# A change to a kernel

A Trainium2 kernel in raw Bass. Each change is traced through the code before it is run; then its result is given, and at the end why.

## The inputs

From the reference program:

~~~python
D_MODEL = 1024
BATCH = 1
SEQ = 512
DEPTH = 1
EPS = 1e-6
GLA_HEADS = 4
GLA_DK = 64
GLA_DV = 128
GLA_GATE_RANK = 16
GLA_TAU = 16.0
GLA_CHUNK = 64
DSA_HEADS = 8
DSA_Q_RANK = 256
DSA_KV_RANK = 128
DSA_HEAD_DIM = 64
DSA_V_DIM = 64
IDX_HEADS = 8
IDX_DIM = 32
DSA_TOPK_MAX = 256
Q_BLOCK = 128
MLSTM_HEADS = 4
MLSTM_DQK = 64
MLSTM_DV = 128
MLSTM_CONV = 4
MLSTM_CHUNK = 64
N_EXPERTS = 64
TOP_K = 6
N_GROUPS = 8
TOPK_GROUPS = 4
EXPERT_FF = 256
SHARED_FF = 256
ROUTED_SCALE = 2.5
TOKEN_BLOCK = 128
GLA_QK = GLA_HEADS * GLA_DK
GLA_V = GLA_HEADS * GLA_DV
DSA_V = DSA_HEADS * DSA_V_DIM
MLSTM_QK = MLSTM_HEADS * MLSTM_DQK
MLSTM_V = MLSTM_HEADS * MLSTM_DV
IN_SIZES = (GLA_QK, GLA_QK, GLA_V, GLA_V, GLA_GATE_RANK,
            DSA_Q_RANK, DSA_KV_RANK, IDX_DIM, IDX_HEADS,
            MLSTM_QK, MLSTM_QK, MLSTM_V, MLSTM_HEADS, MLSTM_HEADS, MLSTM_V,
            3 * D_MODEL)
N_IN = sum(IN_SIZES)
kernel_name = 'hybrid_gla_dsa_mlstm_moe'
~~~

The reference program's inputs, by name, type and shape:

~~~text
x: float32 [1, 512, 1024]
c: float32 [1, 1024]
ada_w: float32 [1, 1024, 6144]
ada_b: float32 [1, 6144]
norm_mix: float32 [1, 1024]
norm_ffn: float32 [1, 1024]
w_in: float32 [1, 1024, 6592]
gla_w_a2: float32 [1, 16, 256]
gla_b_a: float32 [1, 256]
gla_norm: float32 [1, 512]
dsa_norm_q: float32 [1, 256]
dsa_norm_kv: float32 [1, 128]
dsa_w_uq: float32 [1, 256, 8, 64]
dsa_w_uk: float32 [1, 128, 8, 64]
dsa_w_uv: float32 [1, 128, 8, 64]
dsa_w_qi: float32 [1, 256, 8, 32]
mlstm_conv: float32 [1, 4, 512]
mlstm_b_i: float32 [1, 4]
mlstm_b_f: float32 [1, 4]
mlstm_norm: float32 [1, 512]
w_up_a: float32 [1, 512, 1024]
w_up_b: float32 [1, 512, 1024]
w_up_c: float32 [1, 512, 1024]
w_o: float32 [1, 1024, 1024]
router_w: float32 [1, 1024, 64]
router_bias: float32 [1, 64]
exp_w_gate: float32 [1, 64, 1024, 256]
exp_w_up: float32 [1, 64, 1024, 256]
exp_w_down: float32 [1, 64, 256, 1024]
sh_w_gate: float32 [1, 1024, 256]
sh_w_up: float32 [1, 1024, 256]
sh_w_down: float32 [1, 256, 1024]
norm_final: float32 [1024]
~~~

## The kernel

This version passes the check below. Parts that the changes do not touch are left out, as marked.

~~~python
from contextlib import ExitStack
import numpy as np
import concourse.bass as bass
from concourse import mybir
F32 = mybir.dt.float32
F32R = mybir.dt.float32r
I32 = mybir.dt.int32
U32 = mybir.dt.uint32
ALU = mybir.AluOpType
ACT = mybir.ActivationFunctionType
AX = mybir.AxisListType.X
P = 128
# ... lines 13 to 17 left out
IN_SIZES = dict(qa=256, ka=256, va=512, ga=512, a_lr=16, cq=256, ckv=128, k_idx=32, w_idx=8,
                qc=256, kc=256, vc=512, ic=4, fc=4, oc=512, gates=3072)
# ... lines 20 to 24 left out
def tile_cols(i, n=P):
    return slice(i * n, (i + 1) * n)
def merge_steps():
    return [(m, b) for m in range(0, 8, 2) for b in range(3)]
def wo_order():
# ... lines 30 to 46 stand in the diff
    out += [(f"mb{c}", "mb_ready", c + 1) for c in range(3)]
# ... lines 48 to 66 stand in the diff
    for n in range(-1, 8):
        if n < 7:
# ... lines 69 to 89 left out
def hybrid_kernel(nc, a, out):
# ... lines 91 to 102 left out
    with ctx:
        sems = {}
        def sem(name):
            if name not in sems:
                sems[name] = ctx.enter_context(nc.semaphore(name))
            return sems[name]
        def sb(name, shape, dt=F32):
            return ctx.enter_context(nc.sbuf_tensor(name, shape, dt))
        def sb_two(name, shape):
            with nc.sbuf_tensor(name, shape, F32) as plain:
                pass
            parts = sb(name + "_parts", shape, F32R)
# ... lines 115 to 120 left out
        RING = 3
        ring, ringp = sb_two("ring", [P, 2 * RING, 2048])
# ... lines 123 to 128 stand in the diff
        negc = sb("negc", [P, P])
        small = sb("small", [P, T])
        prow = sb("prow", [53, P])
        par = sb("par", [P, 53])
        stat = sb("stat", [P, 16])
        epsc = sb("epsc", [P, 1])
        cs = sb("cs", [P, 8])
        c_in = sb("c_in", [P, 8])
        mod1 = sb("mod1", [P, 16])
        modcol = sb("modcol", [P, 32])
        bif = sb("bif", [4, 2])
        iota = sb("iota", [P, P])
        iota_e = iota[:, 0:E]
        wcol = sb("wcol", [P, TT, 8])
# ... lines 143 to 171 left out
        sga = ra.take(4, T)
# ... lines 173 to 268 left out
        rbias = sb("rbias", [P, E])
        wk = sb("wk", [P, TT, 8])
        slotf, sloti = sb("slotf", [P, TOPK]), sb("sloti", [P, 3, TOPK], I32)
        placef = sb("placef", [P, 2, TOPK])
        row1 = sb("row1", [P, TT, TOPK])
        LISTS = UNITS + 2
        toks, rows_y, absent = (sb(n, [P, LISTS], I32) for n in ("toks", "rows_y", "absent"))
# ... lines 276 to 278 left out
        ucolf = sb("ucolf", [E, 1])
        ucmp = sb("ucmp", [E, 96])
        uexp = sb("uexp", [1, 96], I32)
        npair = sb("npair", [1, 1], I32)
        npf = sb("npf", [1, 64])
        npg = sb("npg", [1, 1])
        iota_u = iota[0:E, 0:96]
        tok_of = [sb(f"tok_of{b}", [P, 1], I32) for b in range(2)]
        row_of = [sb(f"row_of{b}", [P, 1], I32) for b in range(2)]
        eall = sb("eall", [P, TT, 8])
# ... lines 289 to 303 left out
        def load(name, parts, last, split=True):
            n = len(loads)
            loads.append((name, [(slot_view(n, off, *shape), src) for off, shape, src in parts], last))
            if split:
                splits.append(name)
        def load_cols(name, c, last, n=256):
            load(name, [(0, (8, n), w_in[:, :, c:c + n])], last)
# ... lines 311 to 325 stand in the diff
            load_cols(f"w_vc{q}", COL["vc"] + 256 * q, f"vc{q}3")
        for q in range(2):
            load_cols(f"w_oc{q}", COL["oc"] + 256 * q, f"oc{2 * q + 1}")
        load_cols("w_cl0", COL["cq"], "cl1")
        load_cols("w_cl1", COL["ckv"], "cl2", 128)
        for c in range(3, 8):
            load_cond(c)
# ... lines 333 to 339 left out
        load("w_rt", [(0, (8, E), a["router_w"][0].rearrange("(p j) e -> p j e", j=8))], "rt3", split=False)
        load("w_shg", [(0, (8, 256), a["sh_w_gate"][0].rearrange("(p j) f -> p j f", j=8))], "sg1", split=False)
        load("w_shu", [(0, (8, 256), a["sh_w_up"][0].rearrange("(p j) f -> p j f", j=8))], "su1", split=False)
        load("w_shd", [(0, (2, D), a["sh_w_down"][0].rearrange("(p m) n -> p m n", m=2))], "sd31", split=False)
# ... lines 344 to 349 left out
        def loaded(eng, name):
            s, v = landed[name]
            eng.wait_ge(sem(f"ring_loaded{s}"), v)
        def ring_view(name, off, *shape):
            return slot_view(load_at[name], off, *shape)
# ... lines 355 to 362 left out
        def done(eng, name):
            n = number[name]
            eng.wait_ge(sem("products_done"), n + 1)
            return bank[n % BANKS]
        wsm = r0.take(8, P)
        cond0 = [r0.take(T) for _ in range(2)]
        h32 = [r0.take(T) for _ in range(2)]
        adaw = [r0.take(8, 512) for _ in range(3)]
# ... lines 371 to 373 left out
        cond = [*condA, *condC, qlT[:, 0, :], qlT[:, 1, :]]
        wki, wki_lo = sb_two("wki", [P, 8, 32])
        wki_hi = sb("wki_hi", [P, 8, 32], F32R)
# ... lines 377 to 384 left out
        def _(sp):
# ... lines 386 to 409 left out
            const(wki[:, :, :], w_in[:, :, COL["k_idx"]:COL["k_idx"] + 32])
# ... lines 411 to 417 stand in the diff
                if n >= RING:
# ... lines 419 to 424 left out
                    sp.dma_start(dst, src).then_inc(sem(f"ring_loaded{n % RING}"), 16)
# ... lines 426 to 432 stand in the diff
                    sp.dma_start(w_uv, a["dsa_w_uv"][0].rearrange("c h d -> c (h d)")).then_inc(sem("extra_loaded"), 16)
                    sp.dma_start(w_qi, a["dsa_w_qi"][0].rearrange("(k p) h d -> p k (h d)", p=P)).then_inc(sem("extra_loaded"), 16)
                if name == "wg1":
                    sp.wait_ge(sem("oTB_ready"), 4)
                    sp.dma_start(nffn, a["norm_ffn"].to_broadcast([P, D])).then_inc(sem("extra_loaded"), 16)
                    sp.dma_start(modB, a["ada_b"][0:1, 2048:6144].to_broadcast([P, 4096]).rearrange("p (a b) -> p a b", a=4)
# ... lines 439 to 449 left out
            sp.dma_start(nfin, a["norm_final"].rearrange("(o d) -> o d", o=1).to_broadcast([P, D])).then_inc(sem("extra_loaded"), 16)
# ... lines 451 to 497 left out
        def _(pool):
            g = nc.gpsimd
            chain = [0]
            def link(ins):
                chain[0] += 1
                ins.then_inc(sem("pool_chain"), 1)
                pool.wait_ge(sem("pool_chain"), chain[0])
            g.memset(wsm, 0.0).then_inc(sem("cleared"), 1)
            g.memset(epsc[:], EPS)
            link(g.memset(ident[:], 0.0))
# ... lines 508 to 513 stand in the diff
                                 pattern=[[1, P]], channel_multiplier=-1))
            link(g.memset(future[:], 1))
# ... lines 516 to 522 left out
            link(g.iota(level_mask[:, 1, :], pattern=[[0, P]], base=0, channel_multiplier=1))
            link(g.memset(resets, 1.0))
# ... lines 525 to 552 stand in the diff
            g.memset(ones4, 1.0)
# ... lines 554 to 567 stand in the diff
                g.memset(row_of[b][:, :], T * TOPK)
                ins = g.memset(xg[b], 0.0)
# ... lines 570 to 610 left out
        def _(pe):
            mm = nc.tensor.matmul
            nxt = [0]
            def begin(name):
                n = nxt[0]
                assert products[n][0] == name, (products[n][0], name)
                nxt[0] += 1
                if n >= BANKS:
                    _, s, v = products[n - BANKS]
                    pe.wait_ge(sem(s), v)
                return bank[n % BANKS]
            def end(ins):
                ins.then_inc(sem("products_done"), 1)
            pe.wait_ge(sem("cleared"), CONSTS_READY)
            pe.wait_ge(sem("consts_loaded"), NCONST[0])
            b = begin("params")
# ... lines 627 to 637 stand in the diff
                b = begin(f"xT{j}")
                for i in range(TT):
                    ins = nc.tensor.transpose(b[:, tile_cols(i)], xn[:, i, tile_cols(j)], ident[:, :])
                end(ins)
            def triple(out, n, weights, tokens, weights_left=True, name=None):
                if name:
                    split_wait(pe, name, "hi_split")
                for j in range(n):
                    for k in range(2):
                        w, t = weights(j)[0], tokens(j)[k]
                        mm(out, w if weights_left else t, t if weights_left else w, start=(j == 0 and k == 0), stop=False)
                if name:
                    split_wait(pe, name, "lo_split")
                for j in range(n):
                    w, t = weights(j)[1], tokens(j)[0]
                    ins = mm(out, w if weights_left else t, t if weights_left else w, start=False, stop=(j == n - 1))
                end(ins)
            def project(name, piece, m, hi=None, lo=None):
                b = begin(name)
                if piece:
                    n = size_of(piece) // 8
                    hi, lo = hi_view(piece, 8, n), lo_view(piece, 8, n)
                def tokens(j):
                    if name == "small":
                        pe.wait_ge(sem("hT_lo_ready"), j + 1)
                    return hT_hi[:, j, :], hT_lo[:, j, :]
                triple(b[:, :], 8, lambda j: (hi[:, j, tile_cols(m)], lo[:, j, tile_cols(m)]), tokens, name=piece)
            def project_rows(name, piece, i):
                b = begin(name)
                hi, lo = hi_view(piece, 8, 256), lo_view(piece, 8, 256)
                triple(b[:, 0:256], 8, lambda j: (hi[:, j, :], lo[:, j, :]),
                       lambda j: (hT_hi[:, j, tile_cols(i)], hT_lo[:, j, tile_cols(i)]), False, piece)
            pe.wait_ge(sem("few_lo_ready"), 1)
            project("small", None, 0, wsm_hi, wsm_lo)
            pe.wait_ge(sem("small_ready"), 1)
            for f in range(2):
                b = begin(f"la{f}")
                end(mm(b[:, :], w_a2[:, tile_cols(f)], small[0:16, :], start=True, stop=True))
            for f in range(2):
                project(f"qa{f}", "w_qa", f)
            for f in range(2):
                project(f"ka{f}", "w_ka", f)
# ... lines 680 to 685 stand in the diff
                b = begin(f"kd{f}")
                for i in range(TT):
                    ins = nc.tensor.transpose(b[:, tile_cols(i)], kd[:, f, tile_cols(i)], ident[:, :])
# ... lines 689 to 691 left out
            for i in range(3):
                for f in range(2):
                    b = begin(f"st{i}{f}")
                    end(mm(b[:, 0:256], kdr[:, i, f, :], va[:, i, 256 * f:256 * f + 256], start=True, stop=True))
            for l in range(8):
# ... lines 697 to 701 left out
                for g in range(4):
                    p0, tp = 64 * (g // 2), g % 2
                    b = begin(f"scA{l}{g}")
                    for ii in range(2):
                        for f in range(2):
                            t = tile_cols(2 * tp + ii)
# ... lines 708 to 715 stand in the diff
                if h < 4:
                    b = begin(f"oA{h}")
                    for i in range(TT):
                        if i:
                            mm(b[:, tile_cols(i)], state[:, i - 1, h // 2, :], qcz[h % 2][:, h // 2, tile_cols(i)],
                               start=True, stop=False)
                        ins = mm(b[:, tile_cols(i)], va[:, i, tile_cols(h)], S[:, h % 2, i, h // 2, :],
                                 start=(i == 0), stop=True)
                    end(ins)
                if h:
                    pe.wait_ge(sem("squares_ready"), h)
                    b = begin(f"msA{h - 1}")
                    end(mm(b[:, :], ones[:, :], sqA, start=True, stop=True))
            for c in range(3):
                column_sums(f"mb{c}", 4 + c, cond[c])
            for f in range(4):
                project(f"qk{f}", f"w_qkc{f // 2}", f % 2)
            pe.wait_ge(sem("scans_ready"), 1)
            b = begin("uT")
            for i in range(TT):
                ins = nc.tensor.transpose(b[:, 4 * i:4 * i + 4], g4[3][:, tile_cols(i)], ident[0:4, 0:4])
# ... lines 737 to 740 left out
            for m in range(4):
                project(f"oc{m}", f"w_oc{m // 2}", m % 2)
# ... lines 743 to 745 left out
            def mean_square(h):
                pe.wait_ge(sem("squares_ready"), h + 5)
                b = begin(f"msC{h}")
                end(mm(b[:, :], ones[:, :], sqC, start=True, stop=True))
            for h in range(4):
                p0, f = 64 * (h % 2), h // 2
                b = begin(f"bm{h}")
                end(mm(b[:, :], sel4[:, h, :], g4[4], start=True, stop=True))
                b = begin(f"bt{h}")
                end(mm(b[:, :], sel4[:, h, :], g4[5], start=True, stop=True))
                for j in range(TT):
                    b = begin(f"scC{h}{j}")
                    end(mm(b[:, P * j:T], qkc[p0:p0 + 64, 2 + f, tile_cols(j)], qkc[p0:p0 + 64, f, P * j:T],
# ... lines 759 to 766 left out
                else:
                    project(f"cl{h - 1}", f"w_cl{(h - 1) // 2}", (h - 1) % 2)
                b = begin(f"num{h}")
                for j in range(TT):
                    pe.wait_ge(sem("SW_ready"), 4 * h + j + 1)
                    ins = mm(b[:, P * j:T], vc[:, j, tile_cols(h)], SW[:, j, P * j:T], start=(j == 0), stop=(j == 3))
                end(ins)
                b = begin(f"den{h}")
                for j in range(TT):
# ... lines 776 to 781 stand in the diff
                ins = mm(b[:, :], ones[:, :], sqB[:, k, :], start=(k == 0), stop=(k == 1))
# ... lines 783 to 788 stand in the diff
                ins = nc.tensor.transpose(b[:, 8 * i:8 * i + 8], wi0[:, tile_cols(i)], ident[0:8, 0:8])
            end(ins)
            pe.wait_ge(sem("extra_loaded"), 64)
            b = begin("uk")
            for m in range(4):
                ins = nc.tensor.transpose(b[:, tile_cols(m)], w_uk[:, tile_cols(m)], ident[:, :])
# ... lines 795 to 797 left out
            for i in range(TT):
                ins = nc.tensor.transpose(b[:, tile_cols(i)], cn[:, 2, tile_cols(i)], ident[:, :])
            end(ins)
            for m in range(2):
                b = begin(f"qi{m}")
                for k in range(2):
                    ins = mm(b[:, :], w_qi[:, k, tile_cols(m)], cn[:, k, :], start=(k == 0), stop=(k == 1))
# ... lines 805 to 807 left out
            for i in range(1, TT):
                for h in range(8):
                    p0 = 32 * (h % 4)
# ... lines 811 to 816 stand in the diff
                    ins = mm(b[:, :], w_uq[:, k, tile_cols(m)], cn[:, k, :], start=(k == 0), stop=(k == 1))
                end(ins)
            for c in range(3, 8):
                column_sums(f"mb{c}", 4 + c, cond[c])
            pe.wait_ge(sem("ukT_ready"), 1)
            for h in range(8):
# ... lines 823 to 825 left out
                end(mm(b[:, :], ukT[p0:p0 + 64, h // 2, :], qTb[p0:p0 + 64, h // 2, :], start=True, stop=True))
            npt = 0
            for n in range(-1, 8):
                if n < 7:
                    i, g = divmod(n + 1, 2)
                    for h in range(4 * g, 4 * g + 4):
                        pe.wait_ge(sem("ql_ready"), h + 1)
                        b = begin(f"lg{i}{h}")
                        end(mm(b[:, 0:P * (i + 1)], qlT[:, h, tile_cols(i)], cn[:, 2, 0:P * (i + 1)],
# ... lines 835 to 839 left out
                for j in range(i + 1):
                    b = begin(f"pt{i}{g}{j}")
                    for h in range(4):
                        ins = nc.tensor.transpose(b[:, tile_cols(h)], Pn[:, 4 * g + h, tile_cols(j)], ident[:, :])
                    end(ins)
                b = begin(f"ol{i}{g}")
                for j in range(i + 1):
                    npt += 1
                    pe.wait_ge(sem("PT_ready"), npt)
                    ins = mm(b[:, :], ckr[:, j, :], PT[:, j, :], start=(j == 0), stop=(j == i))
                end(ins)
            pe.wait_ge(sem("ol_ready"), 8)
            for m in range(4):
                b = begin(f"ob{m}")
                for q in range(2):
                    h = 2 * m + q
                    ins = mm(b[64 * q:64 * q + 64, :], w_uv[:, 64 * h:64 * h + 64], olT[:, h, :], start=True, stop=True)
                end(ins)
            for n, (m, br) in enumerate(merge_steps()):
                for r in range(2):
                    project(f"gate{m + r}{br}", f"wg{n}", r)
                hi, lo = hi_view(f"wu{n}", 4, 256), lo_view(f"wu{n}", 4, 256)
                pe.wait_ge(sem("oT_lo_ready"), br + 1)
                for r in range(2):
                    b = begin(f"up{m + r}{br}")
                    triple(b[:, :], 4, lambda j: (hi[:, j, tile_cols(r)], lo[:, j, tile_cols(r)]),
# ... lines 866 to 971 left out
            def down(u, b):
# ... lines 973 to 978 left out
                for n in range(2):
                    terms = [(t[b][:, m, :], w[:, m, 512 * n:512 * n + 512]) for m in range(2)
                             for t, w in ((ae_hi, hi), (ae_lo, hi), (ae_hi, lo))]
                    for q, (s_, w) in enumerate(terms):
                        ins = mm(bank[4 + n][:, :], s_, w, start=(q == 0), stop=(q == 5))
# ... lines 984 to 1006 left out
        def _(act):
            A = nc.scalar.activation
            chain = [0]
            def link(ins):
                chain[0] += 1
                ins.then_inc(sem("act_chain"), 1)
                act.wait_ge(sem("act_chain"), chain[0])
            act.wait_ge(sem("cleared"), CONSTS_READY)
            act.wait_ge(sem("consts_loaded"), NCONST[0])
            A(cs[:, :], c_in[:, :], ACT.Silu).then_inc(sem("cs_ready"), 1)
            act.wait_ge(sem("x_loaded"), 16)
            for i in range(TT):
# ... lines 1019 to 1033 stand in the diff
                b = done(act, f"xT{j}")
                if j >= 2:
# ... lines 1036 to 1041 left out
            A(small[:, :], b[:, :], ACT.Copy).then_inc(sem("small_ready"), 1)
# ... lines 1043 to 1047 left out
            for f in range(2):
                b = done(act, f"qa{f}")
                A(qT[:, f, :], b[:, :], ACT.Copy, scale=0.125).then_inc(sem("qa_ready"), 1)
            split_hi("w_va1")
            act.wait_ge(sem("cum_ready"), 1)
            A(ecum, cum, ACT.Exp).then_inc(sem("ecum_ready"), 1)
            act.wait_ge(sem("kdarg_ready"), 1)
            A(decay, arg[0], ACT.Exp).then_inc(sem("kdE_ready"), 1)
# ... lines 1056 to 1061 stand in the diff
                    act.wait_ge(sem("level_ready"), l)
# ... lines 1063 to 1073 stand in the diff
                if h < 4:
                    b = done(act, f"oA{h}")
                    if h:
# ... lines 1077 to 1079 left out
                        A(rsA[(h - 1) % 2], b1[:, :], ACT.Sqrt, scale=1.0 / P,
                          bias=epsc[:, 0:1]).then_inc(sem("root_ready"), 1)
                    A(sqA, b[:, :], ACT.Square).then_inc(sem("squares_ready"), 1)
                else:
                    b = done(act, "msA3")
                    act.wait_ge(sem("oA_read"), 2)
                    A(rsA[1], b[:, :], ACT.Sqrt, scale=1.0 / P, bias=epsc[:, 0:1]).then_inc(sem("root_ready"), 1)
# ... lines 1087 to 1091 left out
            split_hi("w_vc0")
            split_hi("w_vc1")
            for f in range(4):
                act.wait_ge(sem("conv_ready"), f + 1)
                A(qkc[:, f, :], qkc[:, f, :], ACT.Silu).then_inc(sem("qkc_ready"), 1)
            split_hi("w_oc0")
            split_hi("w_oc1")
            for m in range(4):
                b = done(act, f"oc{m}")
                A(soc[:, m, :], b[:, :], ACT.Sigmoid).then_inc(sem("outgate_ready"), 1)
            A(wki_hi[:, :, :], wki[:, :, :], ACT.Copy).then_inc(sem("few_hi_ready"), 1)
            split_hi("w_cl0")
            def root_c(h):
# ... lines 1105 to 1107 left out
                A(rsC, b[:, :], ACT.Sqrt, scale=1.0 / P, bias=epsc[:, 0:1]).then_inc(sem("root_ready"), 1)
            for h in range(4):
# ... lines 1110 to 1125 left out
                if h == 0:
                    split_hi("w_cl1")
                    b = done(act, "kidx")
                    for q in range(4):
                        ins = A(kidxT[32 * q:32 * q + 32, :], b[0:32, :], ACT.Copy)
# ... lines 1131 to 1142 stand in the diff
                b = done(act, f"qi{m}")
                A(qiT[:, m, :], b[:, :], ACT.Copy, scale=float(32 ** -0.5)).then_inc(sem("qi_ready"), 1)
            for i in range(1, TT):
                for h in range(8):
                    n = 8 * (i - 1) + h
                    b = done(act, f"ix{i}{h}")
# ... lines 1149 to 1154 stand in the diff
            for h in range(8):
                b = done(act, f"ql{h}")
                A(qlT[:, h, :], b[:, :], ACT.Copy, scale=0.125).then_inc(sem("ql_ready"), 1)
            for n in range(-1, 8):
                for k in range(4):
# ... lines 1160 to 1168 left out
                    if n >= 0 and k <= i:
# ... lines 1170 to 1172 left out
                        A(PT[:, k, :], b[:, :], ACT.Copy).then_inc(sem("PT_ready"), 1)
                if n == 4:
                    split_hi("wg0")
                    split_hi("wu0")
            for m in range(4):
                b = done(act, f"ob{m}")
                A(oT[1][:, m, :], b[:, :], ACT.Copy).then_inc(sem("oTB_ready"), 1)
            act.wait_ge(sem("oTB_ready"), 4)
            for br in range(3):
                A(oT_hi[br], oT[br][:, :, :], ACT.Copy).then_inc(sem("oT_hi_ready"), 1)
            for n, (m, br) in enumerate(merge_steps()):
                names = (f"wg{n + 1}", f"wu{n + 1}") if n < 11 else ("wo0", "wo1")
                split_hi(names[0])
# ... lines 1186 to 1190 left out
                split_hi(names[1])
                if br == 2:
                    for r in range(2):
                        act.wait_ge(sem("mT_ready"), m + r + 1)
                        A(mT_hi[:, m + r, :], mT[:, m + r, :], ACT.Copy).then_inc(sem("mT_hi_ready"), 1)
            split_hi("wo2")
            split_hi("wo3")
# ... lines 1198 to 1201 left out
            for j in range(8):
                b = done(act, f"hT2{j}")
                A(hT[:, j, :], b[:, :], ACT.Copy).then_inc(sem("h2T_ready"), 1)
# ... lines 1205 to 1207 left out
            for m in range(2):
                b = done(act, f"sg{m}")
                A(sgS[m], b[:, :], ACT.Silu).then_inc(sem("sg_ready"), 1)
            act.wait_ge(sem("table_ready"), 1)
            more = act.value_load(npair[0:1, 0:1], min_val=1, max_val=UNITS // 2 - 1)
            def weights_hi(n, c, k):
                act.wait_ge(sem(f"w_loaded{c}{k}"), n)
                A(w_hi[c][k], w_raw[c][k], ACT.Copy).then_inc(sem("gu_hi_ready" if k < 2 else "down_hi_ready"), 1)
            def turned(v, c):
                for half in range(2):
                    act.wait_ge(sem("turned"), 2 * v + half + 1)
                    A(xe_hi[c][:, 512 * half:512 * half + 512], bank[half][:, :], ACT.Copy).then_inc(sem("xe_hi_ready"), 1)
            def gated(v, c):
                act.wait_ge(sem("gu_used"), 2 * v + 2)
                A(sge[c], bank[2 + c][:, 0:FF], ACT.Silu).then_inc(sem("sge_ready"), 1)
# ... lines 1223 to 1226 left out
            def store_y(u, b, stored):
                act.wait_ge(sem(f"y_stored{b}"), stored)
                for n in range(2):
# ... lines 1230 to 1233 left out
                    A(ys[b][:, 512 * n:512 * n + 512], bank[4 + n][:, :], ACT.Copy).then_inc(sem("y_read"), 1)
# ... lines 1235 to 1259 left out
            def first_choice(i):
# ... lines 1261 to 1263 left out
                A(routed[i % 2], yk[i % 2][:, 0, :], ACT.Copy, scale=wk[:, i, 0:1]).then_inc(sem("first_ready"), 1)
# ... lines 1265 to 1272 left out
        def _(dve):
            v = nc.vector
            chain = [0]
            def link(ins):
                chain[0] += 1
                ins.then_inc(sem("dve_chain"), 1)
                dve.wait_ge(sem("dve_chain"), chain[0])
# ... lines 1280 to 1290 left out
            b = done(dve, "params")
            v.tensor_copy(par[:, :], b[:, 0:53]).then_inc(sem("params_ready"), 1)
# ... lines 1293 to 1314 stand in the diff
            def split_lo(name):
                n = size_of(name)
# ... lines 1317 to 1328 stand in the diff
                v.tensor_tensor(mod1[:, d0:d0 + 4], b[:, 0:4], par[:, 8 + 4 * c:12 + 4 * c], ALU.add
                                ).then_inc(sem("mc_ready"), 1)
            dve.wait_ge(sem("mc_ready"), 4)
# ... lines 1332 to 1340 left out
            split_lo("w_qa")
            split_lo("w_ka")
# ... lines 1343 to 1360 left out
            split_lo("w_va0")
            split_lo("w_va1")
            c8 = cum.rearrange("p f (i t) -> p (f i) t", t=P)
            a8 = arg[0].rearrange("p f (i t) -> p (f i) t", t=P)
            v.tensor_tensor(a8, c8[:, :, P - 1:P].to_broadcast([P, 8, P]), c8, ALU.subtract).then_inc(sem("kdarg_ready"), 1)
# ... lines 1366 to 1378 left out
            def level_arg(l):
# ... lines 1380 to 1382 left out
                ref = cv[:, :, h - 1:h].to_broadcast([P, 1024 // (2 * h), h])
# ... lines 1384 to 1387 left out
            def level_mul(l):
                h = (P // 2) >> l
                dve.wait_ge(sem("E_ready"), l + 1)
                if l >= 2:
                    dve.wait_ge(sem("products_done"), number[f"scA{l - 2}3"] + 1)
                def halves(t):
                    return t.rearrange("p f t -> p (f t)").rearrange("p (n b) -> p n b", b=2 * h)
                v.tensor_tensor(halves(kE[l % 2])[:, :, 0:h], halves(kT)[:, :, 0:h], halves(decay)[:, :, 0:h], ALU.mult)
                v.tensor_tensor(halves(qE[l % 2])[:, :, h:2 * h], halves(qT)[:, :, h:2 * h],
                                halves(decay)[:, :, h:2 * h], ALU.mult).then_inc(sem("level_ready"), 1)
            def level_merge(l):
                m = level_mask[:, l:l + 1, :].to_broadcast([P, 4, P])
                for g in range(4):
                    b = done(dve, f"scA{l}{g}")
                    if l:
                        dve.wait_ge(sem("intra_done"), 4 * (l - 1) + g + 1)
                    tp = g % 2
                    v.copy_predicated(S[:, g // 2, 2 * tp:2 * tp + 2, :, :].rearrange("p i f t -> p (i f) t"), m,
                                      b[:, :].rearrange("p (n t) -> p n t", t=P)).then_inc(sem("intra_done"), 1)
            level_arg(0)
            for i in range(3):
                for f in range(2):
                    b = done(dve, f"st{i}{f}")
                    for p in range(2):
                        r = slice(64 * p, 64 * p + 64)
                        if i == 0:
                            ins = v.tensor_copy(state[r, i, f, :], b[r, tile_cols(p)])
                        else:
                            ins = v.scalar_tensor_tensor(out=state[r, i, f, :], in0=state[r, i - 1, f, :],
                                                         scalar=ecum[r, f, P * i + P - 1:P * i + P],
                                                         in1=b[r, tile_cols(p)], op0=ALU.mult, op1=ALU.add)
                    ins.then_inc(sem("state_ready"), 1)
                dve.wait_ge(sem("state_ready"), 2 * i + 2)
            for l in range(7):
                level_mul(l)
                if l < 6:
# ... lines 1424 to 1436 stand in the diff
                    dve.wait_ge(sem("oTA_ready"), h)
# ... lines 1438 to 1442 left out
                v.tensor_tensor(oT[0][:, h, :], hA, sga[:, h, :], ALU.mult).then_inc(sem("oTA_ready"), 1)
# ... lines 1444 to 1459 left out
            for f in range(4):
# ... lines 1461 to 1471 left out
                if f >= 2:
                    split_lo(f"w_vc{f - 2}")
            b = done(dve, "uT")
            v.tensor_copy(ucol, b[:, 0:16].rearrange("p (i h) -> p i h", i=TT)).then_inc(sem("u_ready"), 1)
            for q in range(2):
# ... lines 1477 to 1479 left out
                split_lo(f"w_oc{q}")
# ... lines 1481 to 1483 left out
            split_lo("w_cl0")
# ... lines 1485 to 1487 left out
            def finish_c(h):
                dve.wait_ge(sem("root_ready"), h + 5)
# ... lines 1490 to 1496 stand in the diff
                def arg_c(j):
# ... lines 1498 to 1527 left out
                if h == 0:
                    split_lo("w_cl1")
# ... lines 1530 to 1540 left out
            for n in range(2):
                dve.wait_ge(sem("root_ready"), n + 9)
# ... lines 1543 to 1551 left out
            for i in range(1, TT):
                N = P * (i + 1)
                for h in range(8):
                    n = 8 * (i - 1) + h
                    dve.wait_ge(sem("relu_ready"), n + 1)
# ... lines 1557 to 1867 left out
~~~

## The check

Each version is built for the chip and then run in the instruction-level simulator with its race detector on. The run must end, and the outputs must be finite and agree with the reference within bounds. A version can fail by a data race, a semaphore race, a deadlock, NaN or inf, wrong values, a read of memory that it has not written, or a refusal by the build. The simulator fills memory that was never written with NaN and refuses most reads of bytes that still belong to an earlier tile.

## Change 1, to the kernel above

~~~diff
--- before.py
+++ after.py
@@ -30,17 +30,22 @@
     return [(i, q) for q in range(2) for i in range(4)] + [(i, q) for i in range(4) for q in (2, 3)]
 def product_order():
     out = [("params", "params_ready", 1)]
-    out += [(f"mc{c}", "mc_ready", c + 1) for c in range(4)]
+    for c in range(4):
+        out += [(f"pa{c}", "cond_ready", c + 1), (f"mc{c}", "mc_ready", c + 1)]
     out += [(f"xT{j}", "hT_ready", j + 1) for j in range(8)]
     out += [("small", "small_ready", 1)]
     out += [(f"la{f}", "z_ready", f + 1) for f in range(2)]
     out += [(f"qa{f}", "qa_ready", f + 1) for f in range(2)]
     out += [(f"ka{f}", "ka_ready", f + 1) for f in range(2)]
     out += [(f"va{q}{i}", "v_ready", 4 * q + i + 1) for q in range(2) for i in range(4)]
+    out += [("pb0", "cond_ready", 5)]
     out += [(f"kd{f}", "kdr_ready", f + 1) for f in range(2)]
     out += [(f"st{i}{f}", "state_ready", 2 * i + f + 1) for i in range(3) for f in range(2)]
-    out += [(f"scA{l}{g}", "intra_done", 4 * l + g + 1) for l in range(8) for g in range(4)]
-    out += [(f"ga{m}", "outgate_ready", m + 1) for m in range(4)]
+    for l in range(8):
+        out += [(f"scA{l}{g}", "intra_done", 4 * l + g + 1) for g in range(4)]
+        out += [("pb1", "cond_ready", 6)] if l == 1 else []
+        out += [(f"ga{l - 2}", "outgate_ready", l - 1)] if l in range(2, 6) else []
+        out += [("pb2", "cond_ready", 7)] if l == 6 else []
     for h in range(5):
         out += [(f"oA{h}", "oA_read", h + 1)] if h < 4 else []
         out += [(f"msA{h - 1}", "root_ready", h)] if h >= 1 else []
@@ -48,19 +53,21 @@
     out += [(f"qk{f}", "qk_ready", f + 1) for f in range(4)]
     out += [("uT", "u_ready", 1)]
     out += [(f"vc{q}{i}", "v_ready", 4 * q + i + 9) for q in range(2) for i in range(4)]
-    out += [(f"oc{m}", "outgate_ready", m + 5) for m in range(4)]
+    out += [(f"oc{m}", "outgate_ready", m + 6) for m in range(4)]
     for h in range(4):
         out += [(f"bm{h}", "SW_ready", 4 * h + 4), (f"bt{h}", "floor_ready", h + 1)]
         out += [(f"scC{h}{j}", "SW_ready", 4 * h + j + 1) for j in range(4)]
         out += [(f"msC{h - 1}", "root_ready", h + 4)] if h else []
         out += [(f"cl{h - 1}", "craw_ready", h) if h else ("kidx", "kidx_ready", 1)]
         out += [(f"num{h}", "hC_ready", h + 1), (f"den{h}", "den_read", h + 1)]
-    out += [("msC3", "root_ready", 8)]
-    out += [("msq", "root_ready", 9), ("mskv", "root_ready", 10)]
+    out += [("msC3", "root_ready", 8), ("pb3", "cond_ready", 8)]
+    out += [("msq", "root_ready", 9), ("mskv", "root_ready", 10), ("pb4", "cond_ready", 9)]
     out += [("wi", "wcol_ready", 1), ("uk", "ukT_ready", 1)]
     out += [("ckr", "ckr_ready", 1)]
     out += [(f"qi{m}", "qi_ready", m + 1) for m in range(2)]
-    out += [(f"ix{i}{h}", "relu_ready", 8 * (i - 1) + h + 1) for i in range(1, 4) for h in range(8)]
+    for i in range(1, 4):
+        out += [(f"ix{i}{h}", "relu_ready", 8 * (i - 1) + h + 1) for h in range(8)]
+        out += [(f"pb{4 + i}", "cond_ready", 9 + i)]
     out += [(f"q{m}", "q_ready", m + 1) for m in range(4)]
     out += [(f"mb{c}", "mb_ready", c + 1) for c in range(3, 8)]
     out += [(f"ql{h}", "ql_ready", h + 1) for h in range(8)]
@@ -123,6 +130,7 @@
         arena, arenap = sb_two("arena", [P, 22528])
         ident = sb("ident", [P, P])
         ones = sb("ones", [P, P])
+        groups = sb("groups", [P, P])
         causal = sb("causal", [P, P])
         before = sb("before", [P, P])
         future = sb("future", [P, P], I32)
@@ -311,15 +319,16 @@
         def load_cond(c):
             for h in range(2):
                 load(f"adr{c}{h}", [(0, (4, 512), ada[:, 4 * h:4 * h + 4, 2048 + 512 * c:2560 + 512 * c])],
-                     ("further_ready", 1 + 2 * c + h), split=False)
+                     f"pb{c}", split=False)
         load_cols("w_qa", COL["qa"], "qa1")
         load_cols("w_ka", COL["ka"], "ka1")
         for q in range(2):
             load_cols(f"w_va{q}", COL["va"] + 256 * q, f"va{q}3")
-        for c in range(3):
-            load_cond(c)
+        load_cond(0)
+        load_cond(1)
         for q in range(2):
             load_cols(f"w_ga{q}", COL["ga"] + 256 * q, f"ga{2 * q + 1}")
+        load_cond(2)
         for q in range(2):
             load_cols(f"w_qkc{q}", COL["qc"] + 256 * q, f"qk{2 * q + 1}")
         for q in range(2):
@@ -411,7 +420,7 @@
             const(rbias[:, :], a["router_bias"].to_broadcast([P, E]))
             for c in range(4):
                 if c == 3:
-                    done(sp, "mc0")
+                    done(sp, "pa0")
                 sp.dma_start(adaw[c % 3], ada[:, :, 512 * c:512 * c + 512]).then_inc(sem(f"ada_loaded{c % 3}"), 16)
             def ring_load(n):
                 name, parts, last = loads[n]
@@ -426,7 +435,7 @@
             n = 0
             while n < len(loads):
                 name = loads[n][0]
-                if name == "adr60":
+                if name == "adr50":
                     sp.wait_ge(sem("oTC_ready"), 4)
                     sp.dma_start(w_uq, a["dsa_w_uq"][0].rearrange("(k p) h d -> p k (h d)", p=P)).then_inc(sem("extra_loaded"), 16)
                     sp.dma_start(w_uk, a["dsa_w_uk"][0].rearrange("c h d -> c (h d)")).then_inc(sem("extra_loaded"), 16)
@@ -508,6 +517,9 @@
             link(g.affine_select(out=ident[:], in_=ident[:], compare_op=ALU.not_equal, fill=1.0, base=0,
                                  pattern=[[-1, P]], channel_multiplier=1))
             link(g.memset(ones[:], 1.0))
+            link(g.memset(groups[:], 0.0))
+            for q in range(4):
+                link(g.memset(groups[32 * q:32 * q + 1], 1.0))
             link(g.affine_select(out=causal[:], in_=ones[:], compare_op=ALU.is_ge, fill=0.0, base=0,
                                  pattern=[[1, P]], channel_multiplier=-1))
             link(g.affine_select(out=before[:], in_=ones[:], compare_op=ALU.is_gt, fill=0.0, base=0,
@@ -525,28 +537,11 @@
             link(g.memset(resets.rearrange("p (i t) -> p i t", i=TT)[:, :, 0:1], 0.0))
             link(g.memset(stat[:], 0.0))
             pool.sem_inc(sem("cleared"), 1)
-            def further_condition(c):
-                for h in range(2):
-                    loaded(pool, f"adr{c}{h}")
-                    w = ring_view(f"adr{c}{h}", 0, 4, 512)
-                    weights = cs[:, 4 * h:4 * h + 4].rearrange("p (j o) -> p j o", o=1).to_broadcast([P, 4, 512])
-                    link(g.tensor_tensor(w, w, weights, ALU.mult))
-                    link(g.tensor_tensor(w[:, 0:2, :], w[:, 0:2, :], w[:, 2:4, :], ALU.add))
-                    if h == 0:
-                        ins = g.tensor_tensor(cond[c], w[:, 0, :], w[:, 1, :], ALU.add)
-                    else:
-                        link(g.tensor_tensor(w[:, 0, :], w[:, 0, :], w[:, 1, :], ALU.add))
-                        ins = g.tensor_tensor(cond[c], cond[c], w[:, 0, :], ALU.add)
-                    ins.then_inc(sem("further_ready"), 1)
-                    pool.wait_ge(sem("further_ready"), 2 * c + h + 1)
             pool.wait_ge(sem("hT_ready"), 8)
             pool.wait_ge(sem("small_ready"), 1)
             for t in (qE[0], qE[1], kE[0], kE[1], qcz[0], qcz[1], S):
                 ins = g.memset(t, 0.0)
             ins.then_inc(sem("cleared"), 1)
-            pool.wait_ge(sem("cs_ready"), 1)
-            for c in range(3):
-                further_condition(c)
             pool.wait_ge(sem("oTA_ready"), 4)
             pool.wait_ge(sem("mb_ready"), 3)
             g.memset(raw, 0.0)
@@ -554,14 +549,10 @@
             link(g.memset(sel4, 0.0))
             g.affine_select(out=sel4, in_=sel4, compare_op=ALU.not_equal, fill=1.0, base=0,
                             pattern=[[-1, 4], [0, P]], channel_multiplier=1).then_inc(sem("cleared"), 1)
-            for c in range(3, 6):
-                further_condition(c)
             pool.wait_ge(sem("oTC_ready"), 4)
             g.iota(distv, pattern=[[1, 896]], base=-384, channel_multiplier=-1,
                    allow_small_or_imprecise_dtypes=True)
             g.memset(Dm, NEG_MASK).then_inc(sem("cleared"), 1)
-            for c in range(6, 8):
-                further_condition(c)
             pool.wait_ge(sem("x2_ready"), 4)
             pool.wait_ge(sem("lists_ready"), 1)
             for b in range(2):
@@ -627,11 +618,28 @@
             end(nc.tensor.transpose(b[:, 0:53], prow[0:53, :], ident[0:53, 0:53]))
             def column_sums(name, c, sums):
                 b = begin(name)
-                pe.wait_ge(sem("cond_ready" if c < 4 else "further_ready"), 2 * (c % 4 if c < 4 else c - 4) + 2)
+                pe.wait_ge(sem("cond_ready"), c + 1)
                 for m in range(4):
-                    ins = mm(b[:, m:m + 1], sums[:, tile_cols(m)], ones[:, 0:1], start=True, stop=True)
+                    ins = mm(b[:, m:m + 1], sums[:, tile_cols(m)], groups[:, 0:1], start=True, stop=True)
                 end(ins)
+            def condition(name, halves):
+                b = begin(name)
+                for h in range(2):
+                    w = halves(h)
+                    for q in range(4):
+                        k = 4 * h + q
+                        ins = mm(b[32 * q:32 * q + 32, :], cs[:, k:k + 1].to_broadcast([P, 32]), w[:, q, :],
+                                 start=(h == 0), stop=(h == 1))
+                end(ins)
+            def further_condition(c):
+                def halves(h):
+                    loaded(pe, f"adr{c}{h}")
+                    return ring_view(f"adr{c}{h}", 0, 4, 512)
+                condition(f"pb{c}", halves)
+            pe.wait_ge(sem("cs_ready"), 1)
             for c in range(4):
+                pe.wait_ge(sem(f"ada_loaded{c % 3}"), 32 if c == 3 else 16)
+                condition(f"pa{c}", lambda h: adaw[c % 3][:, 4 * h:4 * h + 4, :])
                 column_sums(f"mc{c}", c, cond0[c % 2])
             for j in range(8):
                 pe.wait_ge(sem("xn_ready"), TT)
@@ -680,6 +688,7 @@
             for q in range(2):
                 for i in range(TT):
                     project_rows(f"va{q}{i}", f"w_va{q}", i)
+            further_condition(0)
             pe.wait_ge(sem("kd_ready"), 1)
             kd = decay
             for f in range(2):
@@ -708,8 +717,10 @@
                             ins = mm(b[:, tile_cols(2 * ii + f)], ksrc[p0:p0 + 64, f, t], qsrc[p0:p0 + 64, f, t],
                                      start=True, stop=True)
                     end(ins)
-            for m in range(4):
-                project(f"ga{m}", f"w_ga{m // 2}", m % 2)
+                if l in (1, 6):
+                    further_condition(1 if l == 1 else 2)
+                if l in range(2, 6):
+                    project(f"ga{l - 2}", f"w_ga{(l - 2) // 2}", l % 2)
             pe.wait_ge(sem("state_ready"), 6)
             pe.wait_ge(sem("intra_done"), 32)
             for h in range(5):
@@ -776,6 +787,7 @@
                     ins = mm(b[:, P * j:T], ones[:, :], SW[:, j, P * j:T], start=(j == 0), stop=(j == 3))
                 end(ins)
             mean_square(3)
+            further_condition(3)
             pe.wait_ge(sem("squares_ready"), 11)
             b = begin("msq")
             for k in range(2):
@@ -783,6 +795,7 @@
             end(ins)
             b = begin("mskv")
             end(mm(b[:, :], ones[:, :], sqB[:, 2, :], start=True, stop=True))
+            further_condition(4)
             pe.wait_ge(sem("wi0_ready"), 1)
             b = begin("wi")
             for i in range(TT):
@@ -811,6 +824,7 @@
                     b = begin(f"ix{i}{h}")
                     end(mm(b[:, 0:P * (i + 1)], qiT[p0:p0 + 32, h // 4, tile_cols(i)],
                            kidxT[p0:p0 + 32, 0:P * (i + 1)], start=True, stop=True))
+                further_condition(4 + i)
             for m in range(4):
                 b = begin(f"q{m}")
                 for k in range(2):
@@ -1019,15 +1033,25 @@
                 link(A(junk, x[:, i, :], ACT.Square, accum_out=stat[:, i:i + 1]))
             A(stat[:, 4:8], stat[:, 0:4], ACT.Sqrt, scale=1.0 / D, bias=epsc[:, 0:1]).then_inc(sem("rms_ready"), 1)
             act.wait_ge(sem("rstd_ready"), 1)
+            def keep_condition(name, out):
+                b = done(act, name)
+                A(out, b[:, :], ACT.Copy).then_inc(sem("cond_ready"), 1)
             for i in range(TT):
                 A(xn[:, i, :], x[:, i, :], ACT.Copy, scale=stat[:, 8 + i:9 + i]).then_inc(sem("xn_ready"), 1)
+            for c in range(3):
+                if c >= 2:
+                    done(act, f"mc{c - 2}")
+                keep_condition(f"pa{c}", cond0[c % 2])
             def split_hi(name):
                 loaded(act, name)
                 n = size_of(name)
                 A(hi_view(name, 1, n), ring_view(name, 0, 1, n), ACT.Copy).then_inc(sem("hi_split"), 1)
             act.wait_ge(sem("consts_loaded"), NCONST[0])
             A(wsm_hi, wsm, ACT.Copy).then_inc(sem("few_hi_ready"), 1)
-            for name in ("w_qa", "w_ka", "w_va0"):
+            split_hi("w_qa")
+            done(act, "mc1")
+            keep_condition("pa3", cond0[1])
+            for name in ("w_ka", "w_va0"):
                 split_hi(name)
             act.wait_ge(sem("mod1_ready"), 1)
             for j in range(8):
@@ -1056,6 +1080,10 @@
             for f in range(2):
                 b = done(act, f"kd{f}")
                 A(kdr[:, :, f, :], b[:, :].rearrange("p (i k) -> p i k", i=TT), ACT.Copy).then_inc(sem("kdr_ready"), 1)
+            keep_condition("pb0", cond[0])
+            def out_gate(m):
+                b = done(act, f"ga{m}")
+                A(sga[:, m, :], b[:, :], ACT.Copy).then_inc(sem("outgate_ready"), 1)
             for l in range(7):
                 act.wait_ge(sem("arg_ready"), l + 1)
                 if l:
@@ -1063,11 +1091,16 @@
                 else:
                     act.wait_ge(sem("products_done"), number["kd1"] + 1)
                 A(decay, arg[l % 2], ACT.Exp).then_inc(sem("E_ready"), 1)
-                if l in (2, 3):
-                    split_hi(f"w_ga{l - 2}")
-            for m in range(4):
-                b = done(act, f"ga{m}")
-                A(sga[:, m, :], b[:, :], ACT.Silu).then_inc(sem("outgate_ready"), 1)
+                if l == 2:
+                    keep_condition("pb1", cond[1])
+                if l in (1, 3):
+                    split_hi(f"w_ga{l // 2}")
+                if l >= 4:
+                    out_gate(l - 4)
+            out_gate(3)
+            keep_condition("pb2", cond[2])
+            act.wait_ge(sem("outgate_ready"), 4)
+            A(sga, sga, ACT.Silu).then_inc(sem("outgate_ready"), 1)
             split_hi("w_qkc0")
             split_hi("w_qkc1")
             for h in range(5):
@@ -1131,12 +1164,14 @@
                     ins.then_inc(sem("kidx_ready"), 1)
             root_c(3)
             act.wait_ge(sem("oTC_ready"), 4)
+            keep_condition("pb3", cond[3])
             for n in range(3):
                 act.wait_ge(sem("craw_ready"), n + 1)
                 A(sqB[:, n, :], craw[:, n, :], ACT.Square).then_inc(sem("squares_ready"), 1)
             for n, name in enumerate(("msq", "mskv")):
                 b = done(act, name)
                 A(rsB[:, n, :], b[:, :], ACT.Sqrt, scale=1.0 / (256, 128)[n], bias=epsc[:, 0:1]).then_inc(sem("root_ready"), 1)
+            keep_condition("pb4", cond[4])
             b = done(act, "ckr")
             A(ckr, b[:, :].rearrange("p (i k) -> p i k", i=TT), ACT.Copy).then_inc(sem("ckr_ready"), 1)
             for m in range(2):
@@ -1149,6 +1184,7 @@
                     if n >= 2:
                         act.wait_ge(sem("relu_used"), n - 1)
                     A(rl[n % 2][:, 0:P * (i + 1)], b[:, 0:P * (i + 1)], ACT.Relu).then_inc(sem("relu_ready"), 1)
+                keep_condition(f"pb{4 + i}", cond[4 + i])
             for m in range(4):
                 b = done(act, f"q{m}")
                 A(qTb[:, m, :], b[:, :], ACT.Copy).then_inc(sem("q_ready"), 1)
@@ -1293,22 +1329,6 @@
             dve.wait_ge(sem("params_ready"), 1)
             dve.wait_ge(sem("rms_ready"), 1)
             v.reciprocal(stat[:, 8:12], stat[:, 4:8]).then_inc(sem("rstd_ready"), 1)
-            def condition(halves, out):
-                for h in range(2):
-                    w = halves(h)
-                    for j in range(4):
-                        k = 4 * h + j
-                        if k == 0:
-                            ins = v.tensor_scalar(out, w[:, 0, :], cs[:, 0:1], None, ALU.mult)
-                        else:
-                            ins = v.scalar_tensor_tensor(out=out, in0=w[:, j, :], scalar=cs[:, k:k + 1], in1=out,
-                                                         op0=ALU.mult, op1=ALU.add)
-                        if j < 3:
-                            link(ins)
-                    cond_count[0] += 1
-                    ins.then_inc(sem("cond_ready"), 1)
-                    dve.wait_ge(sem("cond_ready"), cond_count[0])
-            cond_count = [0]
             def further_columns(c):
                 b = done(dve, f"mb{c}")
                 v.tensor_copy(modcol[:, 4 * c:4 * c + 4], b[:, 0:4]).then_inc(sem("mb_ready"), 1)
@@ -1317,12 +1337,6 @@
                 split_wait(dve, name, "hi_split")
                 v.tensor_tensor(lo_view(name, 1, n), ring_view(name, 0, 1, n), hi_view(name, 1, n).bitcast(F32),
                                 ALU.subtract).then_inc(sem("lo_split"), 1)
-            dve.wait_ge(sem("cs_ready"), 1)
-            for c in range(4):
-                dve.wait_ge(sem(f"ada_loaded{c % 3}"), 32 if c == 3 else 16)
-                if c >= 2:
-                    done(dve, f"mc{c - 2}")
-                condition(lambda h: adaw[c % 3][:, 4 * h:4 * h + 4, :], cond0[c % 2])
             for c in range(4):
                 b = done(dve, f"mc{c}")
                 d0 = (8, 12, 0, 4)[c]
@@ -1424,13 +1438,13 @@
                     level_arg(l + 1)
                 if l:
                     level_merge(l - 1)
-                if l in (4, 5):
-                    split_lo(f"w_ga{l - 4}")
+                if l in (1, 3):
+                    split_lo(f"w_ga{l // 2}")
             level_merge(6)
             level_merge(7)
             split_lo("w_qkc0")
             split_lo("w_qkc1")
-            dve.wait_ge(sem("outgate_ready"), 4)
+            dve.wait_ge(sem("outgate_ready"), 5)
             for h in range(4):
                 dve.wait_ge(sem("root_ready"), h + 1)
                 if h:
@@ -1490,7 +1504,7 @@
                 link(v.reciprocal(hD, rsC))
                 link(v.scalar_tensor_tensor(out=hD, in0=hC, scalar=par[:, 33 + h:34 + h], in1=hD, op0=ALU.mult,
                                             op1=ALU.mult))
-                dve.wait_ge(sem("outgate_ready"), h + 5)
+                dve.wait_ge(sem("outgate_ready"), h + 6)
                 v.tensor_tensor(oT[2][:, h, :], hD, soc[:, h, :], ALU.mult).then_inc(sem("oTC_ready"), 1)
                 dve.wait_ge(sem("oTC_ready"), h + 1)
             for h in range(4):
~~~

### Trace

1. Hunks in order.
- `product_order`: adds `pa0..3` and `pb0..7`, released by `cond_ready`. `ga*` moves into the level loop, and `oc{m}` is released at `outgate_ready` m+6.
- New SBUF tensor `groups`, [P, P] fp32.
- `load_cond` releases ring slots on product `pb{c}`; `load_cond(2)` goes after `w_ga`.
- SP waits for `pa0` instead of `mc0`. The extra weights load at `adr50`.
- Pool fills `groups`; its `further_condition` is removed.
- PE gets `condition`/`further_condition`, and `column_sums` uses `groups`.
- ACT gets `keep_condition`, earlier `ga` copies and one Silu over `sga`.
- DVE loses `condition`, its `w_ga` splits move, and its outgate waits become 5 and h+6.

2. Arithmetic. For q=0, h=0, `condition` writes `b[0:32, :]` with `cs[:, 0:1].to_broadcast([P, 32])` as stationary and `w[:, 0, :]` as moving. All 32 rows hold sum_p cs[p,0]*w[p,0,n]. h=1 adds k=4. At q=3, k is 3 and 7, in rows 96:128. `column_sums` then contracts with `groups[:, 0:1]`. Are those ones in one row per quadrant? `g.memset(groups[32 * q:32 * q + 1], 1.0)` sets rows 0, 32, 64 and 96 over zeros, so four rows sum to the full eight-k product. Every row of b is written, so the zero weights meet no NaN.

3. Written bits. Four groups are open at once in one bank: h=0 issues start for q=0..3, then h=1 accumulates. Does q=1's start clear q=0's bits? The Trainium skill's PSUM page says `first_mm` clears the bank only on the quadrants written, and groups in different quadrants are independent. Each group is exactly one quadrant, so h=1 adds.

4. Operand rules. The output is 512 fp32, one bank, starting at 0/32/64/96. K is 128 from partition 0. `cs`, `adaw` and the raw `ring_view` are the plain fp32 side; the old in-place tensor ops used the same view. The stationary has step 0 along the free dimension, a per-partition element step, with dim 0 still one row. `ACT.Copy` from PSUM to SBUF is legal. The Pool memsets stay in SBUF and are linked.

5. Who makes `groups` visible? The links precede `pool.sem_inc(sem("cleared"), 1)`, and PE waits `cleared` CONSTS_READY. `cs` is covered by PE's new `cs_ready` wait. No count of `cleared` changes.

6. `cond_ready` values. ACT alone increments: pa0..3 give 1..4, pb0..pb4 give 5..9, pb5..7 give 10..12. The release list has 5, 6, 7, 8, 9, 9+i = 10..12. `column_sums` waits c+1: mc0 at 1, mc3 at 4, mb0 (c=4) at 5, mb7 (c=11) at 12. All match.

7. Preamble cycle? PE does pa0, then mc0 waits on ACT's pa0 copy. ACT first needs rms, `rstd_ready` and the xn copies. DVE needs only `params` and rms before the reciprocal. pa2 overwrites `cond0[0]` after `done(act, "mc0")`; pa3 overwrites `cond0[1]` after mc1. Adaw slot 0 is rewritten after `done(sp, "pa0")`, its only reader. pa3 waits `ada_loaded0` at 32. ACT's `split_hi("w_qa")` before pa3 needs load 0, behind SP's pa0 wait, which PE satisfies without `x`. No cycle.

8. Later users of the adaw area: DVE takes `mc0..mc3` before going on, and mc3 done implies pa3 done, because PE matmuls complete in order. Pool's memsets wait on `hT_ready` 8.

9. Ring, three slots. Loads: w_qa 0, w_ka 1, w_va0 2, w_va1 3, adr00 4, adr01 5, adr10 6, adr11 7, w_ga0 8, w_ga1 9, adr20 10, adr21 11, w_qkc0 12, w_qkc1 13. Load 5 needs va03; 7 and 8 need pb0; 9 and 10 need pb1; 11 needs ga1; 12 needs ga3; 13 needs pb2. PE runs pb1 at l=1, ga0..3 at l=2..5, pb2 at l=6. Each load needs only an earlier product.

10. Level loop, taking BANKS as 8 (its definition is left out). Number kd0 as 0: scA0 8-11, scA1 12-15, pb1 16, scA2 17-20, ga0 21, scA3 22-25, ga1 26, scA4 27-30, ga2 31, scA5 32-35, ga3 36, scA6 37-40, pb2 41, scA7 42-45.
- pb1 needs scA00 merged, DVE trip 1, after E_ready 2.
- ACT trip 2 issues Exp before waiting on pb1, so `level_mul(2)` and merge(1) proceed and scA2 gets banks.
- 24 needs 16: cond_ready 6 from trip 2.
- 29 needs 21: outgate 1, ACT trip 4, after Exp 4, which needs level_ready 4 only.
- 34 needs 26: ACT trip 5. 39 needs 31: trip 6. 44 needs 36: `out_gate(3)` after the loop.
- 49 needs 41: pb2's copy, before the oA work.
No wait points forward.

11. Do splits still come in list order? `hi_split` and `lo_split` see w_ga0 at l=1 and w_ga1 at l=3 on both engines. DVE's trip 1 split waits on ACT's trip 1 split, issued after Exp 1. ACT's w_ga1 split in trip 3 needs pb1 done. `project(..., l % 2)` gives tiles 0,1,0,1 over w_ga0, w_ga0, w_ga1, w_ga1. Correct.

12. Outgate: four copies, a wait for 4, Silu makes 5, oc gives 6..9. DVE waits 5 and h+6, and releases are m+6. Writing `sga` in trip 4 is earlier than before. The takes around `sga = ra.take(4, T)` are left out, so any older occupant cannot be read here; nothing printed shows an overlap.

13. Cond buffers. cond[0] was written from `small_ready` on and now after kdr; cond[3..5] and qlT slots 0 and 1 are also written later than before, still ahead of mb reads. The new write windows start no earlier. ql0 overwrites `qlT[:, 0, :]` after `done(act, "ql0")`, behind mb7.

14. Tail. adr30 is 20: needs oc3; 21 needs cl1; 22 needs cl2; 23 needs pb3. Then SP waits `oTC_ready` 4 before adr50. That needs msC3 and root 8, all before pb3, so no cycle. PE's `extra_loaded` 64 comes after pb4, whose adr41 (23) is issued before that wait. adr50 (24) needs pb3, adr51 pb4, adr60 pb4, adr61 pb5, adr70 pb5, adr71 pb6. ACT takes pb3 after oTC, then squares to 11, roots, pb4, ckr, matching PE order. pb5..7 follow each ix row on both sides.

15. Moved extras: the guard is the same `oTC_ready` 4, which follows every mLSTM product. Their destinations' placement is left out. `groups` adds 512 bytes per partition; the total cannot be formed.

16. Weighing: no fault was met. The riskiest new access is the four interleaved groups in one bank, closed by the quadrant-wide zero region. Hidden aliasing of `sga` and the space total keep some doubt. The forecast is a pass.

Verdict before the run: it passes the check (chance of passing: 82 in 100).

### Result

The version passed the check.

## Why change 1 passed

A near version deadlocked:

~~~text
DeadlockException: Deadlock detected!
simulate(): machine quiescent with 22 timeline(s) still parked — deadlock:
  Core 0: SP waits for PE, PE waits for SP.
  The program has branches, so an instruction said to be still to come may never run.
  Core 0: SP is stuck at I-99 (DMACopy, kernel.py:433): products_done (Sem102) is 54 and must be >= 61. PE I-1288 (Matmult, kernel.py:630) would add 1, but comes 3 instructions after I-1285, where PE is stuck; 313 more instructions would add to it.
[cut]
~~~

From that version to this one:

~~~diff
--- before.py
+++ after.py
@@ -44,6 +44,7 @@
     for l in range(8):
         out += [(f"scA{l}{g}", "intra_done", 4 * l + g + 1) for g in range(4)]
-        out += [(f"pb{l}", "cond_ready", 5 + l)] if l in (1, 2) else []
+        out += [("pb1", "cond_ready", 6)] if l == 1 else []
         out += [(f"ga{l - 2}", "outgate_ready", l - 1)] if l in range(2, 6) else []
+        out += [("pb2", "cond_ready", 7)] if l == 6 else []
     for h in range(5):
         out += [(f"oA{h}", "oA_read", h + 1)] if h < 4 else []
@@ -717,6 +718,6 @@
                                      start=True, stop=True)
                     end(ins)
-                if l in (1, 2):
-                    further_condition(l)
+                if l in (1, 6):
+                    further_condition(1 if l == 1 else 2)
                 if l in range(2, 6):
                     project(f"ga{l - 2}", f"w_ga{(l - 2) // 2}", l % 2)
@@ -1091,11 +1092,12 @@
                     act.wait_ge(sem("products_done"), number["kd1"] + 1)
                 A(decay, arg[l % 2], ACT.Exp).then_inc(sem("E_ready"), 1)
-                if l in (1, 2):
-                    split_hi(f"w_ga{l - 1}")
-                if l in (2, 3):
-                    keep_condition(f"pb{l - 1}", cond[l - 1])
+                if l == 2:
+                    keep_condition("pb1", cond[1])
+                if l in (1, 3):
+                    split_hi(f"w_ga{l // 2}")
                 if l >= 4:
                     out_gate(l - 4)
             out_gate(3)
+            keep_condition("pb2", cond[2])
             act.wait_ge(sem("outgate_ready"), 4)
             A(sga, sga, ACT.Silu).then_inc(sem("outgate_ready"), 1)
~~~

The placement of `pb2` is the easiest thing to break. `load_cond(2)` stands after the `w_ga` loads, so the ring (`RING = 3`) numbers `w_ga0` 8, `adr20` 10 and `adr21` 11. Load 11 reuses `w_ga0`'s slot, and that slot is released only by its last product, `ga1`.

This version runs `ga0` to `ga3` at l = 2 to 5 and `pb2` at l = 6, through `if l in (1, 6)`. `ga1` therefore precedes PE's wait for `adr21`.

The near version ran `further_condition(l)` at l = 2, ahead of `project(f"ga{l - 2}", ...)`. Counting from `params` = 0, that order gives `pb1` 49, `scA2` 50 to 53, `pb2` 54, `ga0` 55, `scA3` 56 to 59 and `ga1` 60. The message fits exactly: `products_done` is 54 and SP needs 61, which is `ga1` + 1. PE is stuck 3 instructions before the matmul that adds 1, so likely at the first of `pb2`'s second four, waiting for `adr21`. SP waits for `ga1`, PE for `adr21`.

The deciding rule comes from the code: a load may wait only on products that PE issues before it needs that load. The numerics rest on the skill's PSUM page: `first_mm` clears only the quadrants written, so the four interleaved groups keep their sums. A chip run is not run.

The trace in hindsight. Step 9 decided it: it listed load 11 (`adr21`) as needing `ga1`, and set that against `pb2` at l = 6. Recounted, its load numbers and those of step 14 hold, as do the bank releases of step 10. One word of step 10 is too strong: Exp 4 does not need `level_ready` 4 only, since ACT's trip 4 also waits for `arg_ready` 5. That does not change its result. Step 10 rests on `BANKS` taken as 8, whose definition is left out. Steps 12, 13 and 15 rest on unseen placements: older occupants of `sga`, the `cond` buffers, and the space total. The pass settles these for the checker and the build only; on the chip they remain not run.

To carry over. When products are moved in a kernel whose ring slots are freed by later products, number the loads and check that each load's releasing product, three loads back here, is issued by PE before the product that waits for that load.
